# A change to a kernel

A Trainium2 kernel in Tile. Each change is traced through the code before it is run; then its result is given, and at the end why.

## The inputs

From the reference program:

~~~python
D_MODEL = 1024
BATCH = 1
SEQ = 512
DEPTH = 2
HEAD_DIM = 64
ROPE_THETA = 10000.0
NORM_EPS = 1e-6
PLE_DIM = 256
BLOCK = 128
A_HEADS = 8
IDX_HEADS = 8
IDX_DIM = 64
TOPK_MAX = 256
B_HEADS = 8
B_KV_HEADS = 2
B_WINDOW = 128
C_HEADS = 8
C_PATTERNS = ((128, 1), (512, 4), (2048, 16))
D_HEADS = 4
D_QK_DIM = 64
D_V_DIM = 128
A_WIDTH = A_HEADS * HEAD_DIM
B_WIDTH = B_HEADS * HEAD_DIM
C_WIDTH = C_HEADS * HEAD_DIM
D_WIDTH = D_HEADS * D_V_DIM
EVEN_SPLITS = (A_WIDTH, HEAD_DIM, HEAD_DIM, IDX_HEADS * IDX_DIM, IDX_DIM, IDX_HEADS, A_WIDTH,
               B_WIDTH, B_KV_HEADS * HEAD_DIM, B_KV_HEADS * HEAD_DIM, B_WIDTH)
ODD_SPLITS = (C_WIDTH, C_WIDTH, C_WIDTH, C_WIDTH,
              D_HEADS * 2 * D_QK_DIM, D_HEADS * 2 * D_QK_DIM, D_WIDTH, D_WIDTH)
kernel_name = 'hybrid_dsa_swa_dilated_diff_trunk'
~~~

The reference program's inputs, by name, type and shape:

~~~text
x: float32 [1, 512, 1024]
p: float32 [2, 1, 512, 256]
norm_gain: float32 [2, 1024]
w_in_even: float32 [1, 1024, 3016]
w_out_even: float32 [1, 1024, 1024]
a_q_gain: float32 [1, 64]
a_k_gain: float32 [1, 64]
idx_k_gain: float32 [1, 64]
b_q_gain: float32 [1, 64]
b_k_gain: float32 [1, 64]
b_sinks: float32 [1, 8]
w_in_odd: float32 [1, 1024, 4096]
w_out_odd: float32 [1, 1024, 1024]
c_q_gain: float32 [1, 64]
c_k_gain: float32 [1, 64]
d_q_gain: float32 [1, 64]
d_k_gain: float32 [1, 64]
d_lambda_q1: float32 [1, 64]
d_lambda_k1: float32 [1, 64]
d_lambda_q2: float32 [1, 64]
d_lambda_k2: float32 [1, 64]
d_subln_gain: float32 [1, 128]
ple_norm_gain: float32 [2, 1024]
w_ple_gate: float32 [2, 1024, 1024]
w_ple_proj: float32 [2, 256, 1024]
~~~

## The kernel

This version passes the check below.

~~~python
import math
from contextlib import ExitStack
import numpy as np
import concourse.bass as bass
import concourse.tile as tile
from concourse import mybir
from concourse._compat import with_exitstack
F32 = mybir.dt.float32
F32R = mybir.dt.float32r
AF = mybir.ActivationFunctionType
ALU = mybir.AluOpType
AX = mybir.AxisListType
P = 128
T = 512
NT = T // P
D = 1024
NK = D // P
HD = 64
EPS = 1e-6
BIG = 1.0e30
GONE = -3.0e38
BOOST = 0
NA = True
VECS = ("a_q_gain", "a_k_gain", "idx_k_gain", "b_q_gain", "b_k_gain", "c_q_gain", "c_k_gain", "d_q_gain", "d_k_gain",
        "d_lambda_q1", "d_lambda_k1", "d_lambda_q2", "d_lambda_k2")
CPACK = 1792
TOPK = 128
IDX_SCALE = 512.0 ** -0.5
LAMBDA_INIT = 0.8 - 0.6 * math.exp(-0.3)
EVEN = dict(aq=0, ak=512, av=576, iq=640, ik=1152, iw=1216, ag=1224, bq=1736, bk=2248, bv=2376, bg=2504)
ODD = dict(cq=0, ck=512, cv=1024, cg=1536, dq=2048, dk=2560, dv=3072, dg=3584)
@with_exitstack
def tile_trunk(ctx: ExitStack, tc: tile.TileContext, a: dict, out: bass.AP):
    nc = tc.nc
    PSUM = bass.MemoryType.PSUM
    const = ctx.enter_context(tc.tile_pool(name="const", bufs=1))
    sb = ctx.enter_context(tc.tile_pool(name="sb", bufs=2))
    ps = ctx.enter_context(tc.tile_pool(name="ps", bufs=1, space=PSUM))
    cnt = [0]
    def uid(s):
        cnt[0] += 1
        return f"{s}{cnt[0]}"
    def s_bank():
        return ps.tile([P, 512], F32, name=uid("sk"), tag="sk", bufs=2)
    def t_bank():
        return ps.tile([P, 512], F32, name=uid("tk"), tag="tk", bufs=1)
    def mm_bank():
        return ps.tile([P, 512], F32, name=uid("mm"), tag="mm", bufs=4)
    def o_bank():
        return ps.tile([P, 512], F32, name=uid("ob"), tag="ob", bufs=1)
    def slot(shape, dt=F32):
        return sb.tile(shape, dt, name=uid("slot"), tag="slot", bufs=5)
    def tmp(shape=(P, 512), tag="t", bufs=4, dt=F32):
        return sb.tile(list(shape), dt, name=uid(tag), tag=tag, bufs=bufs)
    def tiny(n, tag="tiny", bufs=8):
        return sb.tile([P, n], F32, name=uid(tag), tag=f"{tag}{n}", bufs=bufs)
    X = const.tile([P, NT, D], F32, name="X")
    def load_x(t):
        nc.sync.dma_start(out=X[:, t, :], in_=a["x"][0, t * P:(t + 1) * P, :])
    def gain_tile(src):
        g = sb.tile([P, D], F32, name=uid("gain"), tag="gain", bufs=1)
        nc.sync.dma_start(out=g, in_=src.partition_broadcast(P))
        return g
    cpack = const.tile([P, CPACK], F32, name="cpack")
    ident = const.tile([P, P], F32, name="ident")
    cs = cpack[:, 0:256].rearrange("p (t d) -> p t d", t=NT)
    sn = cpack[:, 256:512].rearrange("p (t d) -> p t d", t=NT)
    mcausal = cpack[:, 512:1024]
    mwin = cpack[:, 1024:1280]
    mdil = cpack[:, 1280:1792]
    vpack = const.tile([P, len(VECS) * HD + 8], F32, name="vpack")
    mhalf = const.tile([P, 8], F32, name="mhalf")
    nc.vector.memset(mhalf, -0.5)
    def vec(name):
        i = VECS.index(name)
        return vpack[:, i * HD:(i + 1) * HD]
    sinkp = vpack[:, len(VECS) * HD:]
    AT = const.tile([P, 2, NK, T], F32R, name="AT")
    Y = const.tile([P, NK, T], F32, name="Y")
    def hilo(hi, lo, src):
        nc.scalar.copy(out=hi, in_=src)
        nc.vector.tensor_tensor(out=lo, in0=src, in1=hi.bitcast(F32), op=ALU.subtract)
    def load_w(parts, kts):
        raws = []
        n = sum(w for _, w in parts)
        for kt in kts:
            raw = sb.tile([P, 512], F32, name=uid("raw"), tag="raw", bufs=4)
            o = 0
            for src, w in parts:
                nc.sync.dma_start(out=raw[:, o:o + w], in_=src[kt * P:(kt + 1) * P, :])
                o += w
            raws.append((kt, raw[:, :n]))
        return raws, n
    def split_w(raws_n):
        raws, n = raws_n
        pieces = []
        for kt, raw in raws:
            w2 = sb.tile([P, 2, 512], F32R, name=uid("w2"), tag="w2", bufs=8)
            hilo(w2[:, 0, :n], w2[:, 1, :n], raw)
            pieces.append((kt, w2))
        return pieces, n
    def weights(parts, kts):
        out_ = []
        for kt in kts:
            with tc.high_priority(offset=BOOST):
                ps_, n = split_w(load_w(parts, [kt]))
            out_ += ps_
        return out_, n
    gated = {}
    PASSES = ((0, 0), (0, 1), (1, 0))
    def proj_tok(pieces_n, evac, tiles=range(NT), order="kt", act=None):
        pieces, n = pieces_n
        act = AT if act is None else act
        banks = {}
        last = len(pieces) - 1
        def mms(t, i):
            kt, w2 = pieces[i]
            for c, (xa, wa) in enumerate(PASSES):
                nc.tensor.matmul(banks[t][:, :n], act[:, xa, kt, t * P:(t + 1) * P], w2[:, wa, :n],
                                 start=(i == 0 and c == 0), stop=(i == last and c == 2))
        if order == "kt":
            for t in tiles:
                banks[t] = mm_bank()
            for i in range(last + 1):
                for t in tiles:
                    mms(t, i)
            for t in tiles:
                evac(t, banks[t])
        else:
            for t in tiles:
                banks[t] = mm_bank()
                for i in range(last + 1):
                    mms(t, i)
                evac(t, banks[t])
    def proj_gate(pieces_n, y0, done):
        pieces, n = pieces_n
        banks = [mm_bank() for _ in range(4)]
        last = len(pieces) - 1
        for i, (kt, w2) in enumerate(pieces):
            for m in range(4):
                for c, (xa, wa) in enumerate(PASSES):
                    nc.tensor.matmul(banks[m], w2[:, wa, m * P:(m + 1) * P], AT[:, xa, kt, :],
                                     start=(i == 0 and c == 0), stop=(i == last and c == 2))
        d = done * P
        for m in range(4):
            y = Y[:, y0 + m, :]
            th = tmp()
            nc.scalar.activation(out=th, in_=banks[m], func=AF.Tanh, scale=0.5)
            if done:
                nc.vector.scalar_tensor_tensor(out=th[:, :d], in0=th[:, :d], scalar=1.0, in1=banks[m][:, :d],
                                               op0=ALU.add, op1=ALU.mult)
            if done < NT:
                nc.vector.scalar_tensor_tensor(out=y[:, d:], in0=th[:, d:], scalar=1.0, in1=banks[m][:, d:],
                                               op0=ALU.add, op1=ALU.mult)
            if done:
                nc.vector.tensor_tensor(out=y[:, :d], in0=y[:, :d], in1=th[:, :d], op=ALU.mult)
        gated[y0] = True
    def rs_pow(ss, n, eps):
        e = tiny(n)
        nc.gpsimd.tensor_scalar(out=e, in0=ss, scalar1=1.0, scalar2=eps, op0=ALU.mult, op1=ALU.add)
        rs = tiny(n)
        nc.gpsimd.tensor_tensor(out=rs, in0=e, in1=mhalf[:, :n], op=ALU.pow)
        return rs
    def norm_tile(t, g):
        h = sb.tile([P, D], F32, name=uid("h"), tag="h", bufs=1)
        ss = tiny(1)
        nc.scalar.activation(out=h, in_=X[:, t, :], func=AF.Square, scale=1.0 / 32.0, accum_out=ss)
        rs = rs_pow(ss, 1, EPS)
        for half in range(2):
            c = slice(half * 512, half * 512 + 512)
            nc.vector.scalar_tensor_tensor(out=h[:, c], in0=X[:, t, c], scalar=rs[:, 0:1], in1=g[:, c],
                                           op0=ALU.mult, op1=ALU.mult)
            b = s_bank()
            for i in range(4):
                kt = half * 4 + i
                nc.tensor.transpose(b[:, i * P:(i + 1) * P], h[:, kt * P:(kt + 1) * P], ident)
            hs = slice(half * 4, half * 4 + 4)
            bv = b.rearrange("p (k n) -> p k n", k=4)
            hilo(AT[:, 0, hs, t * P:(t + 1) * P], AT[:, 1, hs, t * P:(t + 1) * P], bv)
    def rope_gain(name, qscale):
        tab = sb.tile([P, 2, NT, HD], F32, name=uid("tab"), tag="tab", bufs=3)
        rope_table(tab[:, 0], tab[:, 1], name, qscale)
        return tab
    def rope_table(tabc, tabs, name, qscale):
        g = vec(name)
        nc.vector.scalar_tensor_tensor(out=tabc, in0=cs, scalar=qscale,
                                       in1=g.unsqueeze(1).to_broadcast([P, NT, HD]), op0=ALU.mult, op1=ALU.mult)
        for half in range(2):
            lo, other = half * 32, 32 - half * 32
            nc.vector.scalar_tensor_tensor(out=tabs[:, :, lo:lo + 32], in0=sn[:, :, lo:lo + 32], scalar=qscale,
                                           in1=g[:, other:other + 32].unsqueeze(1).to_broadcast([P, NT, 32]),
                                           op0=ALU.mult, op1=ALU.mult)
    def rope(raw, nh, tabc, tabs, normed):
        if normed:
            sq = tmp()
            nc.scalar.activation(out=sq[:, :nh * HD], in_=raw, func=AF.Square)
            ss = tiny(nh)
            nc.vector.tensor_reduce(out=ss, in_=sq[:, :nh * HD].rearrange("p (h d) -> p h d", h=nh),
                                    axis=AX.X, op=ALU.add)
            rs = rs_pow(ss, nh, HD * EPS)
        else:
            rs = None
        t1 = tmp()
        t2 = tmp()
        nc.vector.tensor_tensor(out=t1[:, :nh * HD].rearrange("p (h d) -> p h d", h=nh),
                                in0=raw.rearrange("p (h d) -> p h d", h=nh), in1=tabc, op=ALU.mult)
        nc.vector.tensor_tensor(out=t2[:, :nh * HD].rearrange("p (h s d) -> p h s d", h=nh, s=2),
                                in0=raw.rearrange("p (h s d) -> p h s d", h=nh, s=2)[:, :, ::-1, :],
                                in1=tabs.rearrange("p h (s d) -> p h s d", s=2), op=ALU.mult)
        nc.vector.tensor_tensor(out=t1[:, :nh * HD], in0=t1[:, :nh * HD], in1=t2[:, :nh * HD], op=ALU.add)
        return t1, rs
    def head_evac(dst, tab, normed=True):
        def evac(t, bank):
            raw = tmp(tag="raww", bufs=2)
            nc.scalar.copy(out=raw, in_=bank)
            bc = [P, 8, HD]
            y, rs = rope(raw, 8, tab[0][:, t, :].unsqueeze(1).to_broadcast(bc),
                         tab[1][:, t, :].unsqueeze(1).to_broadcast(bc), normed)
            if normed:
                nc.vector.tensor_tensor(out=y.rearrange("p (h d) -> p h d", h=8),
                                        in0=y.rearrange("p (h d) -> p h d", h=8),
                                        in1=rs.unsqueeze(2).to_broadcast(bc), op=ALU.mult)
            b = t_bank()
            for i in range(4):
                nc.tensor.transpose(b[:, i * P:(i + 1) * P], y[:, i * P:(i + 1) * P], ident)
            nc.scalar.copy(out=dst[:, :, t * P:(t + 1) * P], in_=b.rearrange("p (k n) -> p k n", k=4))
        return evac
    def exp_rows(bank, o, n, mask, init, nm, den):
        pr = sb.tile([P, 512], F32, name=uid("pr"), tag="pr", bufs=6)
        nc.vector.tensor_tensor_reduce(out=pr[:, :n], in0=bank[:, o:o + n], in1=mask, scale=1.0,
                                       scalar=init, op0=ALU.add, op1=ALU.min, accum_out=nm)
        nc.scalar.activation(out=pr[:, :n], in_=pr[:, :n], func=AF.Exp, scale=-1.0, bias=nm,
                             accum_out=den)
        return pr
    def probs_t(prs, nkb):
        outs = []
        groups = [[0, 1]] if nkb * len(prs) <= 4 and len(prs) == 2 else [[j] for j in range(len(prs))]
        for grp in groups:
            b = t_bank()
            o = 0
            pt = sb.tile([P, 512], F32, name=uid("pt"), tag="pt", bufs=2)
            for j in grp:
                mine = []
                for kb in range(nkb):
                    nc.tensor.transpose(b[:, o:o + P], prs[j][:, kb * P:(kb + 1) * P], ident)
                    mine.append(pt[:, o:o + P])
                    o += P
                outs.append(mine)
            nc.scalar.copy(out=pt[:, :o], in_=b[:, :o])
        return outs
    def scores(qT, kT, p, qb, key0, n, hk):
        outs = []
        for j in range(2):
            bank = s_bank()
            off = 0
            rows = slice(64 * j, 64 * j + 64)
            nc.tensor.matmul(bank[:, off:off + n], qT[rows, p, qb * P:(qb + 1) * P],
                             kT(hk + j)[rows, key0 * P:key0 * P + n], start=True, stop=True)
            outs.append((bank, off))
        return outs
    def attend(qb, key0, qT, kT, V, mask, y0, sink=None, norm_act=False):
        nkb = qb + 1 - key0
        n = nkb * P
        ob = o_bank()
        for p in range(4):
            prs = []
            nm = tiny(2, tag="nm")
            den = tiny(2, tag="den")
            for j, (bank, off) in enumerate(scores(qT, kT, p, qb, key0, n, 2 * p)):
                h = 2 * p + j
                init = 3.0e38 if sink is None else sink[0][:, h:h + 1]
                prs.append(exp_rows(bank, off, n, mask[:, :n], init, nm[:, j:j + 1], den[:, j:j + 1]))
            if sink is not None:
                es = tiny(2, tag="es")
                nc.vector.tensor_tensor(out=es, in0=nm, in1=sink[1][:, 2 * p:2 * p + 2], op=ALU.add)
                nc.scalar.activation(out=es, in_=es, func=AF.Exp)
                nc.vector.tensor_tensor(out=den, in0=den, in1=es, op=ALU.add)
            r = tiny(2, tag="r")
            nc.vector.reciprocal(out=r, in_=den)
            for j in range(2):
                if norm_act:
                    nc.scalar.activation(out=prs[j][:, :n], in_=prs[j][:, :n], func=AF.Copy, scale=r[:, j:j + 1])
                else:
                    nc.vector.tensor_scalar(out=prs[j][:, :n], in0=prs[j][:, :n], scalar1=r[:, j:j + 1],
                                            scalar2=None, op0=ALU.mult)
            pts = probs_t(prs, nkb)
            for kb in range(nkb):
                for j in range(2):
                    nc.tensor.matmul(ob[64 * j:64 * j + 64, p * P:(p + 1) * P], V(2 * p + j, key0 + kb),
                                     pts[j][kb], start=(kb == 0), stop=(kb == nkb - 1))
        put_y(y0, qb, ob, 0.5)
    def put_y(y0, qb, bank, scale):
        ys = Y[:, y0:y0 + 4, qb * P:(qb + 1) * P]
        bv = bank.rearrange("p (k n) -> p k n", k=4)
        if gated.get(y0):
            nc.vector.scalar_tensor_tensor(out=ys, in0=bv, scalar=scale, in1=ys, op0=ALU.mult, op1=ALU.mult)
        else:
            nc.scalar.activation(out=ys, in_=bv, func=AF.Copy, scale=scale)
    def split_y(m):
        hilo(AT[:, 0, m, :], AT[:, 1, m, :], Y[:, m, :])
    def add_x(col):
        def evac(t, bank):
            nc.vector.tensor_tensor(out=X[:, t, col:col + 512], in0=X[:, t, col:col + 512], in1=bank, op=ALU.add)
        return evac
    def ple_pT(layer):
        pT = slot([P, 2, 2, T], F32R)
        for t in range(NT):
            pt_ = tmp()
            nc.sync.dma_start(out=pt_[:, :256], in_=a["p"][layer, 0, t * P:(t + 1) * P, :])
            b = t_bank()
            for i in range(2):
                nc.tensor.transpose(b[:, i * P:(i + 1) * P], pt_[:, i * P:(i + 1) * P], ident)
            bv = b[:, :256].rearrange("p (k n) -> p k n", k=2)
            hilo(pT[:, 0, :, t * P:(t + 1) * P], pT[:, 1, :, t * P:(t + 1) * P], bv)
        return pT
    def ple_half(layer, pT, c):
        pw = slot([P, NT, 512])
        wp = weights([(a["w_ple_proj"][layer][:, c * 512:(c + 1) * 512], 512)], range(2))
        def evac(t, bank):
            nc.scalar.copy(out=pw[:, t, :], in_=bank)
        proj_tok(wp, evac, act=pT)
        return pw
    def cols(w, o, n=512):
        return [(w[:, o:o + n], n)]
    def out_half(wout, y0, order):
        for c in range(2):
            w = weights(cols(wout, c * 512), range(y0, y0 + 4))
            if c == 0:
                for m in range(y0, y0 + 4):
                    split_y(m)
            proj_tok(w, add_x(c * 512), order="kt" if c == 0 else order)
    def ple(layer, pws, last):
        for c in range(2):
            w = weights(cols(a["w_ple_gate"][layer], c * 512), range(NK))
            def evac(t, bank, c=c):
                th = tmp()
                nc.scalar.activation(out=th, in_=bank, func=AF.Tanh, scale=0.5)
                nc.vector.scalar_tensor_tensor(out=th, in0=th, scalar=1.0, in1=pws[c][:, t, :],
                                               op0=ALU.add, op1=ALU.mult)
                xs = X[:, t, c * 512:(c + 1) * 512]
                nc.vector.scalar_tensor_tensor(out=xs, in0=th, scalar=0.5, in1=xs, op0=ALU.mult, op1=ALU.add)
                if last:
                    nc.sync.dma_start(out=out[0, t * P:(t + 1) * P, c * 512:(c + 1) * 512], in_=xs)
            proj_tok(w, evac, order="tok")
    def causal(qb):
        return mcausal[:, (3 - qb) * P:]
    we = a["w_in_even"][0]
    def ecols(k):
        return cols(we, EVEN[k])
    load_x(1)
    nc.sync.dma_start(out=ident, in_=a["c_ident"])
    gain = gain_tile(a["norm_gain"][0])
    wiq = load_w(ecols("iq"), range(4))
    load_x(2)
    norm_tile(1, gain)
    wiq, n = split_w(wiq)
    for kt in range(4, 8):
        wiq += split_w(load_w(ecols("iq"), [kt]))[0]
    wiq = (wiq, n)
    load_x(3)
    nc.sync.dma_start(out=cpack, in_=a["c_pack"])
    load_x(0)
    nc.sync.dma_start(out=vpack, in_=a["c_vecs"].partition_broadcast(P))
    wsm = []
    for i in range(2):
        wr = slot([P, 4, 512])
        nc.sync.dma_start(out=wr[:, :, :456], in_=a["w_small"][i * 512:(i + 1) * 512, :].rearrange("(k p) n -> p k n", p=P))
        wsm.append(wr)
    for t in (2, 3, 0):
        norm_tile(t, gain)
    iqT = slot([P, 4, T])
    proj_tok(wiq, head_evac(iqT, (cs, sn), normed=False), order="tok", tiles=(1, 2, 3))
    wsmall = split_w(([(kt, wsm[kt // 4][:, kt % 4, :456]) for kt in range(NK)], 456))
    ktab = Y[:, 0:4, :].rearrange("p a (b h d) -> p (a b) h d", b=2, h=4).rearrange("p (u t) h d -> p u t h d", u=2)
    for i, (gname, sc) in enumerate((("a_k_gain", 8.0), ("idx_k_gain", 8.0 * IDX_SCALE), ("b_k_gain", 8.0),
                                     ("b_k_gain", 8.0))):
        rope_table(ktab[:, 0, :, i, :], ktab[:, 1, :, i, :], gname, sc)
    kTe = slot([P, 4, T])
    Ve = const.tile([P, NT, 200], F32, name="Ve")
    def small_evac(t, bank):
        raw = tmp(tag="raww", bufs=2)
        nc.scalar.copy(out=raw[:, :256], in_=bank[:, :256])
        nc.scalar.copy(out=Ve[:, t, :], in_=bank[:, 256:456])
        y, rs = rope(raw[:, :256], 4, ktab[:, 0, t], ktab[:, 1, t], True)
        z = tmp()
        nc.vector.tensor_tensor(out=z.rearrange("p (h u d) -> p h u d", h=4, u=2),
                                in0=y[:, :256].rearrange("p (h d) -> p h d", h=4).unsqueeze(2).to_broadcast([P, 4, 2, HD]),
                                in1=rs.unsqueeze(2).unsqueeze(3).to_broadcast([P, 4, 2, HD]), op=ALU.mult)
        b = t_bank()
        for i in range(4):
            nc.tensor.transpose(b[:, i * P:(i + 1) * P], z[:, i * P:(i + 1) * P], ident)
        nc.scalar.copy(out=kTe[:, :, t * P:(t + 1) * P], in_=b.rearrange("p (k n) -> p k n", k=4))
    proj_tok(wsmall, small_evac, order="kt")
    def index(qb):
        n = (qb + 1) * P
        acc = sb.tile([P, n], F32, name=uid("acc"), tag=f"acc{qb}", bufs=1)
        for h in range(8):
            b = s_bank()
            rows = slice(64 * (h % 2), 64 * (h % 2) + 64)
            nc.tensor.matmul(b[:, :n], iqT[rows, h // 2, qb * P:(qb + 1) * P], kTe[rows, 1, :n],
                             start=True, stop=True)
            rel = tmp()
            nc.scalar.activation(out=rel[:, :n], in_=b[:, :n], func=AF.Relu)
            w = Ve[:, qb, 192 + h:193 + h]
            if h == 0:
                nc.vector.scalar_tensor_tensor(out=acc[:, :n], in0=rel[:, :n], scalar=w, in1=causal(qb),
                                               op0=ALU.mult, op1=ALU.subtract)
            else:
                nc.vector.scalar_tensor_tensor(out=acc[:, :n], in0=rel[:, :n], scalar=w, in1=acc[:, :n],
                                               op0=ALU.mult, op1=ALU.add)
        return acc
    def select(qb, acc):
        n = (qb + 1) * P
        for _ in range(TOPK // 8):
            m8 = tiny(8, tag="m8", bufs=2)
            nc.vector.max(out=m8, in_=acc[:, :n])
            nc.vector.match_replace(out=acc[:, :n], in_to_replace=m8, in_values=acc[:, :n], imm_value=GONE)
        nc.vector.tensor_scalar(out=acc[:, :n], in0=acc[:, :n], scalar1=0.5 * GONE, scalar2=BIG,
                                op0=ALU.is_gt, op1=ALU.mult)
        return acc
    tab_bq = rope_gain("b_q_gain", -1.0)
    tab_aq = rope_gain("a_q_gain", -1.0)
    sink = const.tile([P, 2, 8], F32, name="sink")
    nc.vector.tensor_copy(out=sink[:, 1, :], in_=sinkp)
    nc.vector.tensor_scalar(out=sink[:, 0, :], in0=sink[:, 1, :], scalar1=-1.0, scalar2=None, op0=ALU.mult)
    def attend_b(qb):
        k0 = max(0, qb - 1)
        attend(qb, k0, bqT, lambda h: kTe[:, 2 + h // 4, :], lambda h, kb: Ve[:, kb, 64 + 64 * (h // 4):128 + 64 * (h // 4)],
               mwin[:, 0:256] if qb else mwin[:, 128:256], 4, sink=(sink[:, 0, :], sink[:, 1, :]), norm_act=NA)
    def attend_a(qb, mask):
        attend(qb, 0, aqT, lambda h: kTe[:, 0, :], lambda h, kb: Ve[:, kb, 0:64], mask, 0, norm_act=NA)
    wbq = weights(ecols("bq"), range(NK))
    idx = {qb: index(qb) for qb in (1, 2, 3)}
    mA = {0: causal(0), 1: select(1, idx[1])}
    bqT = slot([P, 4, T])
    proj_tok(wbq, head_evac(bqT, (tab_bq[:, 0], tab_bq[:, 1])))
    waq = weights(ecols("aq"), range(NK))
    attend_b(0)
    attend_b(1)
    mA[2] = select(2, idx[2])
    aqT = slot([P, 4, T])
    proj_tok(waq, head_evac(aqT, (tab_aq[:, 0], tab_aq[:, 1])))
    wbg = weights(ecols("bg"), range(NK))
    attend_b(2)
    attend_b(3)
    attend_a(0, mA[0])
    attend_a(1, mA[1])
    mA[3] = select(3, idx[3])
    proj_gate(wbg, 4, 4)
    wag = weights(ecols("ag"), range(NK))
    attend_a(2, mA[2])
    proj_gate(wag, 0, 3)
    wo = a["w_out_even"][0]
    attend_a(3, mA[3])
    out_half(wo, 4, "kt")
    pT = ple_pT(0)
    pw0 = ple_half(0, pT, 0)
    pw1 = ple_half(0, pT, 1)
    pg = gain_tile(a["ple_norm_gain"][0])
    out_half(wo, 0, "tok")
    for t in range(NT):
        norm_tile(t, pg)
    gain = gain_tile(a["norm_gain"][1])
    ple(0, (pw0, pw1), False)
    for t in range(NT):
        norm_tile(t, gain)
    wd = a["w_in_odd"][0]
    def ocols(k):
        return cols(wd, ODD[k])
    tab_ck = rope_gain("c_k_gain", 8.0)
    tab_cq = rope_gain("c_q_gain", -1.0)
    tab_dk = rope_gain("d_k_gain", 8.0)
    tab_dq = rope_gain("d_q_gain", -1.0)
    lq = vpack[:, 9 * HD:13 * HD].rearrange("p (v d) -> p v d", v=4)
    lqv = lq.rearrange("p (u v) d -> p u v d", u=2)
    nc.vector.tensor_tensor(out=lqv[:, :, 0, :], in0=lqv[:, :, 0, :], in1=lqv[:, :, 1, :], op=ALU.mult)
    ld = const.tile([P, 2], F32, name="ld")
    nc.vector.tensor_reduce(out=ld, in_=lqv[:, :, 0, :], axis=AX.X, op=ALU.add)
    nc.scalar.activation(out=ld, in_=ld, func=AF.Exp)
    neglam = const.tile([P, 1], F32, name="neglam")
    nc.vector.tensor_tensor(out=neglam, in0=ld[:, 1:2], in1=ld[:, 0:1], op=ALU.subtract)
    nc.vector.tensor_scalar(out=neglam, in0=neglam, scalar1=-LAMBDA_INIT, scalar2=None, op0=ALU.add)
    subg = const.tile([P, 1], F32, name="subg")
    nc.sync.dma_start(out=subg, in_=a["d_subln_gain"][0].rearrange("(p o) -> p o", o=1))
    nc.vector.tensor_scalar(out=subg, in0=subg, scalar1=0.5 * (1.0 - LAMBDA_INIT) * 128.0 ** 0.5, scalar2=None, op0=ALU.mult)
    def v_evac(dst):
        def evac(t, bank):
            nc.scalar.copy(out=dst[:, t, :], in_=bank)
        return evac
    ckT = slot([P, 4, T])
    proj_tok(weights(ocols("ck"), range(NK)), head_evac(ckT, (tab_ck[:, 0], tab_ck[:, 1])), order="tok")
    cV = slot([P, NT, 512])
    proj_tok(weights(ocols("cv"), range(NK)), v_evac(cV))
    def attend_c(qb):
        attend(qb, 0, cqT, lambda h: ckT[:, h // 2, :], lambda h, kb: cV[:, kb, h * HD:(h + 1) * HD],
               mdil[:, (3 - qb) * P:], 0)
    def attend_d(qb):
        nkb = qb + 1
        n = nkb * P
        ob = o_bank()
        rr = tiny(8, tag="rr", bufs=3)
        for h in range(4):
            nm = tiny(2, tag="nm")
            den = tiny(2, tag="den")
            p1, p2 = [exp_rows(bank, off, n, causal(qb)[:, :n], 3.0e38, nm[:, j:j + 1], den[:, j:j + 1])
                      for j, (bank, off) in enumerate(scores(dqT, lambda x: dkT[:, x // 2, :], h, qb, 0, n, 2 * h))]
            nc.vector.reciprocal(out=rr[:, 2 * h:2 * h + 2], in_=den)
            kap = tiny(1, tag="kap")
            nc.vector.scalar_tensor_tensor(out=kap, in0=den[:, 0:1], scalar=neglam[:, 0:1],
                                           in1=rr[:, 2 * h + 1:2 * h + 2], op0=ALU.mult, op1=ALU.mult)
            nc.vector.scalar_tensor_tensor(out=p1[:, :n], in0=p2[:, :n], scalar=kap[:, 0:1], in1=p1[:, :n],
                                           op0=ALU.mult, op1=ALU.add)
            pts = probs_t([p1], nkb)[0]
            for kb in range(nkb):
                nc.tensor.matmul(ob[:, h * P:(h + 1) * P], pts[kb], dV[:, kb, h * P:(h + 1) * P],
                                 start=(kb == 0), stop=(kb == nkb - 1))
        ss = tiny(4, tag="ss4")
        od = tmp()
        for h in range(4):
            nc.scalar.activation(out=od[:, h * P:(h + 1) * P], in_=ob[:, h * P:(h + 1) * P], func=AF.Square,
                                 scale=rr[:, 2 * h:2 * h + 1], accum_out=ss[:, h:h + 1])
        rs = rs_pow(ss, 4, 128 * EPS)
        nc.vector.tensor_tensor(out=rs, in0=rs, in1=rr.rearrange("p (h c) -> p h c", c=2)[:, :, 0], op=ALU.mult)
        nc.vector.tensor_tensor(out=od.rearrange("p (h d) -> p h d", h=4), in0=ob.rearrange("p (h d) -> p h d", h=4),
                                in1=rs.unsqueeze(2).to_broadcast([P, 4, P]), op=ALU.mult)
        b = t_bank()
        for h in range(4):
            nc.tensor.transpose(b[:, h * P:(h + 1) * P], od[:, h * P:(h + 1) * P], ident)
        put_y(4, qb, b, subg[:, 0:1])
    wcq = weights(ocols("cq"), range(NK))
    gated.clear()
    cqT = slot([P, 4, T])
    proj_tok(wcq, head_evac(cqT, (tab_cq[:, 0], tab_cq[:, 1])))
    wdk = weights(ocols("dk"), range(NK))
    attend_c(0)
    attend_c(1)
    dkT = slot([P, 4, T])
    proj_tok(wdk, head_evac(dkT, (tab_dk[:, 0], tab_dk[:, 1])))
    wdv = weights(ocols("dv"), range(NK))
    attend_c(2)
    dV = slot([P, NT, 512])
    proj_tok(wdv, v_evac(dV))
    wcg = weights(ocols("cg"), range(NK))
    attend_c(3)
    proj_gate(wcg, 0, 4)
    dqT = slot([P, 4, T])
    proj_tok(weights(ocols("dq"), range(NK)), head_evac(dqT, (tab_dq[:, 0], tab_dq[:, 1])))
    wdg = weights(ocols("dg"), range(NK))
    wo = a["w_out_odd"][0]
    attend_d(0)
    attend_d(1)
    attend_d(2)
    proj_gate(wdg, 4, 3)
    attend_d(3)
    out_half(wo, 0, "kt")
    pT = ple_pT(1)
    pw0 = ple_half(1, pT, 0)
    pw1 = ple_half(1, pT, 1)
    pg = gain_tile(a["ple_norm_gain"][1])
    out_half(wo, 4, "tok")
    for t in range(NT):
        norm_tile(t, pg)
    ple(1, (pw0, pw1), True)
def _constants():
    half = HD // 2
    inv = np.float32(10000.0) ** (-np.arange(half, dtype=np.float32) / np.float32(half))
    ang = np.arange(T, dtype=np.float32)[:, None] * inv[None, :].astype(np.float32)
    cos, sin = np.cos(ang).astype(np.float32), np.sin(ang).astype(np.float32)
    p = np.arange(P)[:, None]
    c = np.arange(T)[None, :]
    delta = 3 * P + p - c
    causal = np.where(delta >= 0, 0.0, BIG).astype(np.float32)
    mult = (delta <= 128).astype(np.int64) + (delta % 4 == 0) + (delta % 16 == 0)
    ok = (delta >= 0) & (mult > 0)
    dilated = np.where(ok, -np.log(np.maximum(mult, 1)), BIG).astype(np.float32)
    dist = p + P - np.arange(2 * P)[None, :]
    window = np.where((dist >= 0) & (dist < 128), 0.0, BIG).astype(np.float32)
    def by_tile(m):
        return np.concatenate([m, m], axis=1).reshape(NT, P, HD).transpose(1, 0, 2).reshape(P, NT * HD)
    sgn = np.concatenate([-sin, sin], axis=1).reshape(NT, P, HD).transpose(1, 0, 2).reshape(P, NT * HD)
    pack = np.concatenate([by_tile(cos), sgn, causal, window, dilated], axis=1)
    return {"c_ident": np.eye(P, dtype=np.float32), "c_pack": np.ascontiguousarray(pack.astype(np.float32))}
def _layout(host):
    w = host["w_in_even"][0]
    parts = (("ak", 64), ("ik", 64), ("bk", 128), ("av", 64), ("bv", 128), ("iw", 8))
    more = {
        "w_small": np.ascontiguousarray(np.concatenate([w[:, EVEN[k]:EVEN[k] + n] for k, n in parts], axis=1)),
        "c_vecs": np.ascontiguousarray(np.concatenate([host[k][0] for k in VECS] + [host["b_sinks"][0]])),
    }
    kept = {k: v for k, v in host.items() if k not in VECS and k != "b_sinks"}
    return {**kept, **more, **_constants()}
def kernel(**inputs):
    import concourse.bacc as bacc
    from concourse.bass_utils import run_bass_kernel_spmd
    nc = bacc.Bacc("TRN2", target_bir_lowering=False, num_devices=1)
    host = {k: np.ascontiguousarray(v) for k, v in inputs.items()}
    host = _layout(host)
    arrays, aps = {}, {}
    for name, arr in host.items():
        arrays[f"in_{name}_dram"] = arr
        aps[name] = nc.dram_tensor(f"in_{name}_dram", arr.shape, mybir.dt.from_np(arr.dtype), kind="ExternalInput").ap()
    out = nc.dram_tensor("out_0_dram", (1, T, D), F32, kind="ExternalOutput").ap()
    with tile.TileContext(nc) as tc:
        tile_trunk(tc, aps, out)
    r = run_bass_kernel_spmd(nc, [arrays], core_ids=[0])
    return r.results[0]["out_0_dram"]
~~~

## The check

Each version is built for the chip and then run in the instruction-level simulator with its race detector on. The run must end, and the outputs must be finite and agree with the reference within bounds. A version can fail by a data race, a semaphore race, a deadlock, NaN or inf, wrong values, a read of memory that it has not written, or a refusal by the build. The simulator fills memory that was never written with NaN and refuses most reads of bytes that still belong to an earlier tile. Tile gives a tile its slot at its first write; tiles of one tag take their slots in the order in which the code first writes them, while other ready work may be reordered; a deadlock over slots is found when the kernel is built.

## Change 1, to the kernel above

~~~diff
--- before.py
+++ after.py
@@ -1,3 +1,4 @@
+import heapq
 import math
 from contextlib import ExitStack
 import numpy as np
@@ -10,6 +11,8 @@
 AF = mybir.ActivationFunctionType
 ALU = mybir.AluOpType
 AX = mybir.AxisListType
+PSUM = bass.MemoryType.PSUM
+DRAM = bass.MemoryType.DRAM
 P = 128
 T = 512
 NT = T // P
@@ -20,6 +23,7 @@
 BIG = 1.0e30
 GONE = -3.0e38
 BOOST = 0
+ATT = 0
 NA = True
 VECS = ("a_q_gain", "a_k_gain", "idx_k_gain", "b_q_gain", "b_k_gain", "c_q_gain", "c_k_gain", "d_q_gain", "d_k_gain",
         "d_lambda_q1", "d_lambda_k1", "d_lambda_q2", "d_lambda_k2")
@@ -29,10 +33,141 @@
 LAMBDA_INIT = 0.8 - 0.6 * math.exp(-0.3)
 EVEN = dict(aq=0, ak=512, av=576, iq=640, ik=1152, iw=1216, ag=1224, bq=1736, bk=2248, bv=2376, bg=2504)
 ODD = dict(cq=0, ck=512, cv=1024, cg=1536, dq=2048, dk=2560, dv=3072, dg=3584)
+class _Engine:
+    def __init__(self, program, name):
+        self.program, self.name = program, name
+    def __getattr__(self, method):
+        def call(*args, **kw):
+            self.program.add(self.name, method, args, kw)
+        return call
+class Program:
+    ENGINES = ("tensor", "vector", "scalar", "gpsimd", "sync")
+    LATENCY = {("scalar", "vector"): 141, ("scalar", "tensor"): 240, ("vector", "scalar"): 128, ("vector", "tensor"): 235,
+               ("tensor", "scalar"): 197, ("tensor", "vector"): 196, ("gpsimd", "vector"): 60, ("gpsimd", "scalar"): 60,
+               ("vector", "gpsimd"): 155, ("scalar", "gpsimd"): 61, ("vector", "vector"): 70, ("scalar", "scalar"): 70,
+               ("gpsimd", "gpsimd"): 96, ("tensor", "tensor"): 0}
+    def __init__(self, tc):
+        self.tc = tc
+        for e in self.ENGINES:
+            setattr(self, e, _Engine(self, e))
+        self.calls, self.cost, self.after = [], [], []
+        self.touched, self.users, self.rings, self.bytes = {}, {}, {}, {}
+    @staticmethod
+    def _region(ap):
+        row = 1
+        for n in ap.tensor.shape[1:]:
+            row *= n
+        start, offset = divmod(ap.offset, row)
+        grain = 64 if row > 256 else 1
+        at = np.array([offset])
+        for step, n in list(ap.ap)[1:]:
+            if step:
+                at = (at[:, None] + np.arange(n) * step).ravel()
+        return ap.tensor.name, start, start + ap.ap[0][1], frozenset((at // grain).tolist())
+    @staticmethod
+    def _elements(ap):
+        n = 1
+        for _, c in list(ap.ap)[1:]:
+            n *= c
+        return n
+    def _price(self, engine, method, reads, writes):
+        n = max([self._elements(x) for x in writes] + [self._elements(x) for x in reads if x.space != DRAM] + [1])
+        if engine == "sync":
+            return 450
+        if engine == "gpsimd":
+            return 300 + 165 * n if method == "tensor_tensor" else 162
+        psum = any(x.space == PSUM for x in reads)
+        pointers = sum(self._elements(x) == 1 for x in reads) if n > 1 else 0
+        if engine == "scalar":
+            return (51 if psum else 93) + 0.834 * n + 93 * (pointers + len(writes) - 1)
+        if engine == "vector":
+            tensors = sum(self._elements(x) > 1 for x in reads)
+            fast = method == "tensor_scalar" and not psum
+            return 69 + (0.52 if fast else 1.042) * n + 61 * pointers
+        n = self._elements(writes[0])
+        if method == "transpose":
+            return 107
+        if reads[0].dtype == F32R:
+            return max(107, 0.422 * n)
+        return (134 / 128 if writes[0].ap[0][1] == 64 else 218 / 128) * n
+    def add(self, engine, method, args, kw):
+        i = len(self.calls)
+        self.calls.append((engine, method, args, kw))
+        aps = [(k, x) for k, x in list(enumerate(args)) + list(kw.items()) if isinstance(x, bass.AP)]
+        writes = [x for k, x in aps if k in (0, "out", "accum_out") and x.space != DRAM]
+        reads = [x for k, x in aps if k not in (0, "out", "accum_out") and x.space != DRAM]
+        self.cost.append(self._price(engine, method, reads, writes))
+        if engine == "sync":
+            self.bytes[i] = 4 * P * max(self._elements(x) for x in reads + writes)
+        after = set()
+        found = [(self._region(x), w) for w, xs in ((False, reads), (True, writes)) for x in xs]
+        for (name, p0, p1, at), w in found:
+            for j, v, q0, q1, there in self.touched.setdefault(name, []):
+                if (w or v) and p0 < q1 and q0 < p1 and not at.isdisjoint(there):
+                    after.add(j)
+        for (name, p0, p1, at), w in found:
+            old = self.touched[name]
+            if w:
+                old[:] = [o for o in old if not (p0 <= o[2] and o[3] <= p1 and o[4] <= at)]
+            old.append((i, w, p0, p1, at))
+        for x in reads + writes:
+            tile_ = x.tensor
+            if tile_.name not in self.users:
+                self.rings.setdefault(str(tile_.cap_key), (tile_.bufs or tile_.tag_meta.bufs, []))[1].append(tile_.name)
+                self.users[tile_.name] = []
+            self.users[tile_.name].append(i)
+        after.discard(i)
+        self.after.append(after)
+    def order(self):
+        n = len(self.calls)
+        for bufs, names in self.rings.values():
+            for old, new in zip(names, names[bufs:]):
+                users = set(self.users[new])
+                for i in users:
+                    if self.after[i].isdisjoint(users):
+                        self.after[i].update(self.users[old])
+        then = [[] for _ in range(n)]
+        left = [len(a) for a in self.after]
+        for i, a in enumerate(self.after):
+            for j in a:
+                then[j].append(i)
+        free = dict.fromkeys(self.ENGINES, 0.0)
+        ready = {e: [] for e in self.ENGINES}
+        later = {e: [] for e in self.ENGINES}
+        earliest = [0.0] * n
+        dma = 0.0
+        for i in range(n):
+            if not left[i]:
+                heapq.heappush(later[self.calls[i][0]], (0.0, i))
+        out = []
+        while len(out) < n:
+            t, e = min((max(free[e], 0.0 if ready[e] else later[e][0][0]), e) for e in self.ENGINES
+                       if ready[e] or later[e])
+            while later[e] and later[e][0][0] <= t:
+                heapq.heappush(ready[e], heapq.heappop(later[e])[1])
+            i = heapq.heappop(ready[e])
+            out.append(i)
+            end = free[e] = t + self.cost[i]
+            if e == "sync":
+                dma = max(dma, t + 600) + self.bytes[i] / 360.0
+                end = dma + 900
+            for j in then[i]:
+                earliest[j] = max(earliest[j], end + self.LATENCY.get((e, self.calls[j][0]), 100))
+                left[j] -= 1
+                if not left[j]:
+                    heapq.heappush(later[self.calls[j][0]], (earliest[j], j))
+        self.makespan = max(free.values())
+        return out
+    def issue(self):
+        nc = self.tc.nc
+        et = mybir.EngineType
+        with self.tc.manual_schedule(engines={et.PE, et.DVE, et.Activation, et.Pool, et.SP}):
+            for i in self.order():
+                engine, method, args, kw = self.calls[i]
+                getattr(getattr(nc, engine), method)(*args, **kw)
 @with_exitstack
 def tile_trunk(ctx: ExitStack, tc: tile.TileContext, a: dict, out: bass.AP):
-    nc = tc.nc
-    PSUM = bass.MemoryType.PSUM
+    nc = Program(tc)
     const = ctx.enter_context(tc.tile_pool(name="const", bufs=1))
     sb = ctx.enter_context(tc.tile_pool(name="sb", bufs=2))
     ps = ctx.enter_context(tc.tile_pool(name="ps", bufs=1, space=PSUM))
@@ -102,8 +237,7 @@
     def weights(parts, kts):
         out_ = []
         for kt in kts:
-            with tc.high_priority(offset=BOOST):
-                ps_, n = split_w(load_w(parts, [kt]))
+            ps_, n = split_w(load_w(parts, [kt]))
             out_ += ps_
         return out_, n
     gated = {}
@@ -561,6 +695,7 @@
     for t in range(NT):
         norm_tile(t, pg)
     ple(1, (pw0, pw1), True)
+    nc.issue()
 def _constants():
     half = HD // 2
     inv = np.float32(10000.0) ** (-np.arange(half, dtype=np.float32) / np.float32(half))
~~~

### Trace

1. The diff, hunk by hunk.
 - `import heapq`; module-level `PSUM`, `DRAM`; an unused `ATT = 0`.
 - `_Engine` and `Program`: each `nc.<engine>.<method>` call is recorded, with its cost, predecessors (`after`), tile users and rings per `cap_key`.
 - `order()`: a list schedule; `issue()`: replay under `tc.manual_schedule`.
 - `nc = Program(tc)` replaces `tc.nc`; every pool tag keeps its count.
 - `weights` loses `tc.high_priority(offset=BOOST)`, where BOOST is 0.
 - `nc.issue()` comes after the last `ple`. No shape, index or bank count changes.

2. Are all operands seen? `add` counts positional 0, `out` and `accum_out` as writes, every other AP as a read. Matmul, transpose and memset put the destination at position 0. `scalar=rs[:, 0:1]`, `scale=r[:, j:j + 1]`, `bias=nm`, `in_to_replace`, `in_values`, and `scalar1=r[...]` are keyword APs and become reads. DRAM APs are dropped; inputs are never written and each `out` slice is written once, so no DRAM order is lost. Whether a whole tile is an instance of `bass.AP`, and what `cap_key` and `tag_meta` hold, lies outside the printed lines.

3. Does the coarse region lose an edge? With a row over 256 elements, `grain` is 64. Suppose an old write covers elements 0..63 and a new write covers 0..31: both become {0}, so the old entry is pruned although half of its bytes remain. A later read of 32..63 then finds only the new write. But the new write overlapped the old one in the same test, so `after.add(j)` already puts it after the old one; the order holds transitively. Step 0 dims add nothing; a negative step such as `[:, :, ::-1, :]` is handled by `np.arange(n) * step` from the AP's offset. Views of Y such as `ktab` keep the tensor name Y, so `put_y` waits for the rope reads of those bytes.

4. Do the rings allow more live tiles than slots? `zip(names, names[bufs:])` pairs tile k with k+bufs. Every user of the new tile that does not depend on another user of it takes all users of the old one as predecessors; the others follow transitively. Thus one tile at most is live per residue modulo bufs. For `slot`, bufs 5, the first-touch order is wsm0, wsm1, iqT, kTe, bqT, aqT, pT, pw0, pw1, ckT, cV, cqT, dkT, dV, dqT, pT, pw0, pw1. First trip: aqT waits for wsm0. Middle: pw1 waits for kTe, last read in `attend_a(3, ...)`, recorded earlier; dqT waits for ckT, last read in `attend_c(3)`, earlier. Last: pw1 waits for dkT, finished with `attend_d(3)`. All edges point backwards.

5. Can fixed pairing make a cycle where any free slot would have served? The suspicious tag is `tab`, bufs 3: bq, aq, ck, cq, dk, dq. The pairs are cq on bq, dk on aq, dq on ck. `tab_dq = rope_gain("d_q_gain", -1.0)` is recorded before `proj_tok(weights(ocols("ck"), ...))` reads tab_ck, so this edge points forward. Does anything in the ck projection need tab_dq? Its evacuation uses `raww`, `t`, tiny tiles, a t bank and ckT. The recorded neighbours after dq are the `lqv` write, at vpack columns 576..831, and tab_dq's gain read at 448..511: different grains of 64. The dq writes simply come after the ck reads in the emitted list, so no cycle forms. The second `tabs` half write shares grains with the first and is therefore not a root, yet follows one.

6. The remaining tags. `raw` (4): four iq loads, all split by `split_w(wiq)` before kt=4 is loaded. `w2` (8): each eight-piece set is consumed by its projection before the next set is recorded, for example wbg by `proj_gate(wbg, 4, 4)` before wag. `t` (4): in `small_evac` sq, t1, t2, z are four; the next tile's sq waits for the first sq, already read. `pt` (2) and `pr` (6) cover at least one pair of heads. `gain` (1): pg is loaded after the previous gain's norms are recorded. Every edge goes backwards here.

7. Does the new order break PSUM accumulation? The recorder sees only element overlap, while the Trainium skill's PSUM page says a `first_mm` clears bits over a whole bank in the written quadrants. In `attend`, head pair p=1 with kb=0 and `start` has no recorded edge to p=0's kb=1, in other columns of `ob`. Can it slip between? For p=0, j=0 all kb blocks come from one `nc.scalar.copy(out=pt[:, :o], ...)`. The next pair's transposes wait for this copy through the single `tk` slot, so p=1 becomes ready later.

8. Still, kb=1 enters only after kb=0 ends. `("tensor", "tensor"): 0` makes its `earliest` equal to `free["tensor"]`; the `while later[e] and later[e][0][0] <= t` loop moves it to `ready` before the pop, and its smaller index wins over p=1. The claim needs the V operands ready too. Ve copies are users of the small projection's mm banks, and with four mm slots the bq banks wait for those users; cV is likewise held before cq's banks, and dV before wcg's. So V is complete before the queries exist. The two j halves lie in different quadrants. `attend_d` has one copy per h, hence the same argument. Projection chains own a bank each, and transposes do not accumulate.

9. Can replay deadlock? `out` is one topological order over all five engines, and each engine's queue is a subsequence of it. A wait created from that order points to something emitted earlier; slot waits too, by steps 4 to 6. Semaphores are still generated by Tile on the replayed calls, so data ordering does not depend on the latency table. Pools remain open, since `nc.issue()` runs inside the ExitStack. The removed priority block carried no wait.

10. First reads: `mhalf`'s memset, `ident`, `cpack` and `vpack` loads are recorded and tracked. iqT tile 0 stays unwritten, and `index` runs for qb 1, 2, 3 only, so no read reaches it. `gated` is consulted while recording, in code order, so the branch in `put_y` matches as before.

11. Weighing: no fault followed from the printed lines. The riskiest point is accumulation groups sharing `ob`, closed by the zero tensor-to-tensor latency and index priority in the heap. Second is the forward `tab` edge, which is acyclic. The remaining doubt is the builder attributes and `manual_schedule`, which are not visible. The forecast is that the version passes.

Verdict before the run: it passes the check (chance of passing: 83 in 100).

### Result

The version passed the check.

## Why change 1 passed

A near version deadlocked:

~~~text
DeadlockException: Deadlock detected!
Tile tab868_940 (needed by I-2032, InstTensorScalarPtr from kernel.py::165) is waiting for a slot of tag 'tab' of pool 'sb' (bufs=3); all of that tag's slots are held by tab109_180, tab110_181, tab865_937.
Tile raw125_197 (needed by I-2056, InstDMACopy from kernel.py::165) is waiting for a slot of tag 'raw' of pool 'sb' (bufs=4); all of that tag's slots are held by raw117_189, raw119_191, raw121_193, raw123_195.
Tile mm195_267 (needed by I-2115, InstMatmult from kernel.py::165) is waiting for a slot of tag 'mm' of pool 'ps' (bufs=4); all of that tag's slots are held by mm69_140, mm70_141, mm71_142, mm72_143.
[cut]
~~~

From that version to this one:

~~~diff
--- before.py
+++ after.py
@@ -52,5 +52,5 @@
             setattr(self, e, _Engine(self, e))
         self.calls, self.cost, self.after = [], [], []
-        self.touched, self.users, self.rings, self.gate, self.bytes = {}, {}, {}, {}, {}
+        self.touched, self.users, self.rings, self.bytes = {}, {}, {}, {}
     @staticmethod
     def _region(ap):
@@ -114,10 +114,6 @@
             tile_ = x.tensor
             if tile_.name not in self.users:
-                bufs, names = self.rings.setdefault(str(tile_.cap_key), (tile_.bufs or tile_.tag_meta.bufs, []))
-                self.gate[tile_.name] = self.users[names[-bufs]] if len(names) >= bufs else []
+                self.rings.setdefault(str(tile_.cap_key), (tile_.bufs or tile_.tag_meta.bufs, []))[1].append(tile_.name)
                 self.users[tile_.name] = []
-                names.append(tile_.name)
-            if after.isdisjoint(self.users[tile_.name]):
-                after.update(self.gate[tile_.name])
             self.users[tile_.name].append(i)
         after.discard(i)
@@ -125,4 +121,10 @@
     def order(self):
         n = len(self.calls)
+        for bufs, names in self.rings.values():
+            for old, new in zip(names, names[bufs:]):
+                users = set(self.users[new])
+                for i in users:
+                    if self.after[i].isdisjoint(users):
+                        self.after[i].update(self.users[old])
         then = [[] for _ in range(n)]
         left = [len(a) for a in self.after]
~~~

The place most likely to break was the `tab` ring, bufs 3: `tab_dq` is fourth after `tab_aq` and reuses the place of `tab_ck`, but `rope_gain("d_q_gain", -1.0)` is recorded before the ck projection reads `tab_ck`. That edge points forward in recording order. The passing version adds it in `order()`, after recording has finished, with `self.after[i].update(self.users[old])`, so it holds every reader of `tab_ck`.

The near version called `after.update(self.gate[tile_.name])` inside `add`. The gate was the live list `self.users[names[-bufs]]`, copied when only the three writes of `tab_ck` stood in it. cq and dk had complete gates, since bq and aq were fully recorded; dq did not, so it could be emitted early.

The message fits: tab109 and tab110 are bq and aq, tab865 to tab868 are ck, cq, dk, dq by call order. dq waits while bq, aq and ck hold all three slots. Likely its Vector write heads the queue in front of work those holders need, and the `raw` and `mm` waits follow.

The deciding rule comes from code and message: under a fixed order on an engine, the first write of a tile must come after the last use on that same engine of the tile whose slot it takes.

On a chip. No chip run of this version is shown, and a pass in the simulator leaves that open.

The trace in hindsight. Step 5 decided it: it picked the forward edge from `tab_ck` to `tab_dq` and, with step 4's "all users of the old one as predecessors", showed why it is acyclic and complete. It did not say that this depends on adding edges after recording. Recounted and sound: the 18 first touches of `slot`, vpack 448..511, the four `t` tiles. Step 5 gives the `lqv` write as vpack 576..831, which is the whole `lq` view; the write covers 576..639 and 704..767 and the rest is read, still in other grains than 448..511. Step 11 put the shared `ob` groups above the `tab` edge; the near run broke on `tab`. Steps 2 and 11 left open `bass.AP`, `cap_key` and `manual_schedule`; the pass settles them for this build and simulator only.

To carry over. When a recorder adds slot-reuse edges for a fixed instruction order, check whether the old tile's users are all recorded when the edge is made, above all where several tiles of one tag are written ahead of the readers of the first.
